# MoE token gather: main-slot and small-slot gathers of the paired turns merged into one set of matmuls over four PSUM banks

A Trainium2 kernel in raw Bass, reviewed for correctness before it was run.

## The reference

~~~python
import jax
import jax.numpy as jnp
from jax import lax
import numpy as np
D_MODEL = 1024
BATCH = 1
SEQ = 256
DEPTH = 2
GRID_W = 64
CTX_LEN = 256
CHUNK = 128
ROWS_PER_CHUNK = CHUNK // GRID_W
A_GROUPS = 4
A_DIM = 128
A_WIDTH = A_GROUPS * A_DIM
B_HEADS = 4
B_DIM = 128
B_WIDTH = B_HEADS * B_DIM
MIX_WIDTH = A_WIDTH + B_WIDTH
REC_HEADS = 8
REC_DK = 128
REC_DV = 128
REC_WIDTH = REC_HEADS * REC_DV
SCAN_CHUNK = 64
D_FF = 2816
N_EXPERTS = 8
TOP_K = 2
D_EXPERT = 3584
EPS = 1e-6
F_FLOOR = 1e-30
kernel_name = 'hybrid_fourier_gmlp_hgrn2_moe_dit'
def rmsnorm(x, gain):
    xf = x.astype(jnp.float32)
    y = xf * lax.rsqrt(jnp.mean(xf * xf, axis=-1, keepdims=True) + EPS)
    return (y * gain.astype(jnp.float32)).astype(x.dtype)
def ada_mod(cond, w, b):
    m = jax.nn.silu(cond) @ w + b
    return jnp.split(m[..., None, :], 6, axis=-1)
def modulate(h, shift, scale):
    return h * (1.0 + scale) + shift
def even_mixer(h, w_in, gmlp_w, gmlp_b, w_out, n_chunks):
    bsz, t, _ = h.shape
    p = h @ w_in
    a = p[..., :A_WIDTH].reshape(bsz, t, A_GROUPS, A_DIM)
    uv = jax.nn.gelu(p[..., A_WIDTH:], approximate=False).reshape(bsz, t, 2, B_HEADS, B_DIM)
    u, v = uv[:, :, 0], uv[:, :, 1]
    ya = jnp.real(jnp.fft.fft2(a.astype(jnp.float32), axes=(1, 3), norm='ortho'))
    vf = v.astype(jnp.float32)
    vn = (vf - jnp.mean(vf, axis=-1, keepdims=True)) * lax.rsqrt(jnp.var(vf, axis=-1, keepdims=True) + EPS)
    vn = vn.reshape(bsz, n_chunks, CHUNK, B_HEADS, B_DIM)
    z = jnp.einsum('hts,bnshc->bnthc', gmlp_w.astype(jnp.float32), vn) + gmlp_b.astype(jnp.float32).T[:, :, None]
    yb = u.astype(jnp.float32) * z.reshape(bsz, t, B_HEADS, B_DIM)
    y = jnp.concatenate([ya.reshape(bsz, t, A_WIDTH), yb.reshape(bsz, t, B_WIDTH)], axis=-1)
    return y.astype(h.dtype) @ w_out
def split_heads(a):
    return a.reshape(a.shape[0], a.shape[1], REC_HEADS, -1)
def hgrn_gates(z, lb):
    lb = lb.reshape(REC_HEADS, REC_DK)
    f = lb + (1.0 - lb) * jax.nn.sigmoid(z)
    log_f = jnp.log(jnp.maximum(f, F_FLOOR))
    k = (1.0 - lb) * jax.nn.sigmoid(-z)
    return k, log_f
def rec_query_gate(p):
    q = jax.nn.silu(split_heads(p[..., :REC_WIDTH].astype(jnp.float32))) * REC_DK ** -0.5
    g = p[..., REC_WIDTH:2 * REC_WIDTH]
    return q, g
def rec_state_inputs(p_state, lb_fwd, lb_bwd):
    zf, zb, i = [split_heads(a.astype(jnp.float32)) for a in jnp.split(p_state, 3, axis=-1)]
    return i, hgrn_gates(zf, lb_fwd), hgrn_gates(zb, lb_bwd)
def gla_scan(q, k, v, log_f, s0):
    bsz, t, nh, _ = q.shape
    nc = t // SCAN_CHUNK
    def chunks(a):
        return a.reshape(bsz, nc, SCAN_CHUNK, nh, a.shape[-1]).transpose(1, 0, 3, 2, 4)
    lower = jnp.tril(jnp.ones((SCAN_CHUNK, SCAN_CHUNK), dtype=bool))[:, :, None]
    def step(s, blk):
        qc, kc, vc, gc = blk
        b = jnp.cumsum(gc, axis=2)
        diff = b[:, :, :, None, :] - b[:, :, None, :, :]
        decay = jnp.where(lower, jnp.exp(jnp.where(lower, diff, 0.0)), 0.0)
        scores = jnp.einsum('bhtd,bhsd,bhtsd->bhts', qc, kc, decay)
        o = scores @ vc + jnp.einsum('bhtd,bhde->bhte', qc * jnp.exp(b), s)
        b_end = b[:, :, -1:, :]
        s_new = jnp.exp(b_end[:, :, 0, :, None]) * s + jnp.einsum('bhsd,bhse->bhde', kc * jnp.exp(b_end - b), vc)
        return s_new, o
    s_fin, o = lax.scan(step, s0, (chunks(q), chunks(k), chunks(v), chunks(log_f)))
    return o.transpose(1, 0, 3, 2, 4).reshape(bsz, t, nh, -1), s_fin
def gla_final_state(k, v, log_f):
    b = jnp.cumsum(log_f, axis=1)
    return jnp.einsum('bthd,bthe->bhde', k * jnp.exp(b[:, -1:] - b), v)
def flip(a):
    return jnp.flip(a, axis=1)
def bidir_scan(q, i, fwd, bwd, s_fwd, s_bwd):
    o_f, sf_out = gla_scan(q, fwd[0], i, fwd[1], s_fwd)
    o_b, sb_out = gla_scan(flip(q), flip(bwd[0]), flip(i), flip(bwd[1]), s_bwd)
    return o_f + flip(o_b), sf_out, sb_out
def rec_output(o, g, gain, w_out, dtype):
    bsz, t = o.shape[:2]
    y = rmsnorm(o, gain.reshape(REC_HEADS, REC_DV)) * jax.nn.silu(split_heads(g.astype(jnp.float32)))
    return y.reshape(bsz, t, REC_WIDTH).astype(dtype) @ w_out
def swiglu(h, w1, w3, w2):
    return (jax.nn.silu(h @ w1) * (h @ w3)) @ w2
def moe_swiglu(h, router_w, w1, w3, w2):
    logits = (h @ router_w).astype(jnp.float32)
    top_v, top_i = lax.top_k(logits, TOP_K)
    top_p = jax.nn.softmax(top_v, axis=-1)
    comb = jnp.sum(jax.nn.one_hot(top_i, N_EXPERTS, dtype=jnp.float32) * top_p[..., None], axis=-2).astype(h.dtype)
    y = jnp.zeros_like(h)
    for e in range(N_EXPERTS):
        y = y + comb[..., e:e + 1] * swiglu(h, w1[e], w3[e], w2[e])
    return y
def setup_inputs(seed: int = 0) -> dict:
    key = jax.random.key(seed)
    ks = jax.random.split(key, 24)
    n_even = (DEPTH + 1) // 2
    n_odd = DEPTH // 2
    def nrm(k, shape, scale):
        return jax.random.normal(k, shape, jnp.float32) * scale
    def gain(k, shape, noise=0.02):
        return 1.0 + nrm(k, shape, noise)
    return {
        'x': nrm(ks[0], (BATCH, SEQ, D_MODEL), 1.0),
        'c': nrm(ks[1], (BATCH, D_MODEL), 1.0),
        'ctx': nrm(ks[2], (BATCH, CTX_LEN, D_MODEL), 1.0),
        'c_ctx': nrm(ks[3], (D_MODEL,), 1.0),
        'w_ada': nrm(ks[4], (DEPTH, D_MODEL, 6 * D_MODEL), 0.5 * D_MODEL ** -0.5),
        'b_ada': nrm(ks[5], (DEPTH, 6 * D_MODEL), 0.02),
        'norm_mix': gain(ks[6], (DEPTH, D_MODEL)),
        'norm_ffn': gain(ks[7], (DEPTH, D_MODEL)),
        'norm_out': gain(ks[8], (D_MODEL,)),
        'w_in_even': nrm(ks[9], (n_even, D_MODEL, A_WIDTH + 2 * B_WIDTH), D_MODEL ** -0.5),
        'gmlp_w': nrm(ks[10], (n_even, B_HEADS, CHUNK, CHUNK), 0.5 * CHUNK ** -0.5),
        'gmlp_b': gain(ks[11], (n_even, B_HEADS, CHUNK)),
        'w_out_even': nrm(ks[12], (n_even, MIX_WIDTH, D_MODEL), MIX_WIDTH ** -0.5),
        'w_in_odd': nrm(ks[13], (n_odd, D_MODEL, 5 * REC_WIDTH), D_MODEL ** -0.5),
        'rec_lb': gain(ks[14], (n_odd, 2, REC_WIDTH), 0.1),
        'rec_norm': gain(ks[15], (n_odd, REC_WIDTH)),
        'w_out_odd': nrm(ks[16], (n_odd, REC_WIDTH, D_MODEL), REC_WIDTH ** -0.5),
        'ffn_w1': nrm(ks[17], (n_even, D_MODEL, D_FF), D_MODEL ** -0.5),
        'ffn_w3': nrm(ks[18], (n_even, D_MODEL, D_FF), D_MODEL ** -0.5),
        'ffn_w2': nrm(ks[19], (n_even, D_FF, D_MODEL), D_FF ** -0.5),
        'router_w': nrm(ks[20], (n_odd, D_MODEL, N_EXPERTS), D_MODEL ** -0.5),
        'moe_w1': nrm(ks[21], (n_odd, N_EXPERTS, D_MODEL, D_EXPERT), D_MODEL ** -0.5),
        'moe_w3': nrm(ks[22], (n_odd, N_EXPERTS, D_MODEL, D_EXPERT), D_MODEL ** -0.5),
        'moe_w2': nrm(ks[23], (n_odd, N_EXPERTS, D_EXPERT, D_MODEL), D_EXPERT ** -0.5),
    }
def reference(x, c, ctx, c_ctx, w_ada, b_ada, norm_mix, norm_ffn, norm_out,
              w_in_even, gmlp_w, gmlp_b, w_out_even,
              w_in_odd, rec_lb, rec_norm, w_out_odd,
              ffn_w1, ffn_w3, ffn_w2, router_w, moe_w1, moe_w3, moe_w2):
    bsz, n_lat, _ = x.shape
    rows = n_lat // GRID_W
    lat_chunks = rows // ROWS_PER_CHUNK
    ctx_chunks = ctx.shape[1] // CHUNK
    lb_soft = jax.nn.softmax(rec_lb.astype(jnp.float32), axis=0)
    lower_bounds = jnp.clip(jnp.cumsum(lb_soft, axis=0) - lb_soft[:1], 0.0, 1.0)
    zero_state = jnp.zeros((bsz, REC_HEADS, REC_DK, REC_DV), jnp.float32)
    xc = ctx
    for layer in range(DEPTH):
        last = layer == DEPTH - 1
        j = layer // 2
        sh_m, sc_m, g_m, sh_f, sc_f, g_f = ada_mod(c, w_ada[layer], b_ada[layer])
        sh_mc, sc_mc, g_mc, sh_fc, sc_fc, g_fc = ada_mod(c_ctx, w_ada[layer], b_ada[layer])
        h = modulate(rmsnorm(x, norm_mix[layer]), sh_m, sc_m)
        if layer % 2 == 0:
            y = even_mixer(h, w_in_even[j], gmlp_w[j], gmlp_b[j], w_out_even[j], lat_chunks)
            if not last:
                hc = modulate(rmsnorm(xc, norm_mix[layer]), sh_mc, sc_mc)
                xc = xc + g_mc * even_mixer(hc, w_in_even[j], gmlp_w[j], gmlp_b[j], w_out_even[j], ctx_chunks)
            x = x + g_m * y
        else:
            lb_f, lb_b = lower_bounds[j, 0], lower_bounds[j, 1]
            w_in = w_in_odd[j]
            hc = modulate(rmsnorm(xc, norm_mix[layer]), sh_mc, sc_mc)
            if last:
                ic, fwc, bwc = rec_state_inputs(hc @ w_in[:, 2 * REC_WIDTH:], lb_f, lb_b)
                s_f = gla_final_state(fwc[0], ic, fwc[1])
                s_b = gla_final_state(flip(bwc[0]), flip(ic), flip(bwc[1]))
            else:
                pc = hc @ w_in
                qc, gc = rec_query_gate(pc)
                ic, fwc, bwc = rec_state_inputs(pc[..., 2 * REC_WIDTH:], lb_f, lb_b)
                oc, s_f, s_b = bidir_scan(qc, ic, fwc, bwc, zero_state, zero_state)
                xc = xc + g_mc * rec_output(oc, gc, rec_norm[j], w_out_odd[j], xc.dtype)
            p = h @ w_in
            q, g = rec_query_gate(p)
            i, fw, bw = rec_state_inputs(p[..., 2 * REC_WIDTH:], lb_f, lb_b)
            o, _, _ = bidir_scan(q, i, fw, bw, s_f, s_b)
            x = x + g_m * rec_output(o, g, rec_norm[j], w_out_odd[j], x.dtype)
        hf = modulate(rmsnorm(x, norm_ffn[layer]), sh_f, sc_f)
        if layer % 2 == 0:
            x = x + g_f * swiglu(hf, ffn_w1[j], ffn_w3[j], ffn_w2[j])
            if not last:
                hfc = modulate(rmsnorm(xc, norm_ffn[layer]), sh_fc, sc_fc)
                xc = xc + g_fc * swiglu(hfc, ffn_w1[j], ffn_w3[j], ffn_w2[j])
        else:
            x = x + g_f * moe_swiglu(hf, router_w[j], moe_w1[j], moe_w3[j], moe_w2[j])
            if not last:
                hfc = modulate(rmsnorm(xc, norm_ffn[layer]), sh_fc, sc_fc)
                xc = xc + g_fc * moe_swiglu(hfc, router_w[j], moe_w1[j], moe_w3[j], moe_w2[j])
    return rmsnorm(x, norm_out)
_drawn_inputs = setup_inputs
def setup_inputs(seed=0):
    import zlib
    import numpy as np
    out = dict(_drawn_inputs(seed))
    spreads = {}
    factors = {'ctx': 8.0,
     'c_ctx': 8.0,
     'norm_mix': 6.547,
     'norm_ffn': 10.754,
     'norm_out': 9.193,
     'gmlp_b': 6.526,
     'rec_norm': 25.106}
    for name, (base, spread) in spreads.items():
        noise = np.random.default_rng([zlib.crc32(name.encode()), seed]).standard_normal(out[name].shape)
        drawn = base * np.exp(spread * noise) if base else spread * noise
        out[name] = jnp.asarray(drawn.astype(out[name].dtype))
    for name, factor in factors.items():
        out[name] = (out[name] * factor).astype(out[name].dtype)
    return out
~~~

## The kernel before

This version passed the check below.

Parts that the change does not touch are left out, as marked.

~~~python
from contextlib import ExitStack
import numpy as np
import concourse.bass as bass
from concourse import mybir
F32 = mybir.dt.float32
F32R = mybir.dt.float32r
U8 = mybir.dt.uint8
U32 = mybir.dt.uint32
I32 = mybir.dt.int32
ALU = mybir.AluOpType
ACT = mybir.ActivationFunctionType
AX = mybir.AxisListType
P = 128
D = 1024
KT = D // P
N_LAT = 256
N_CTX = 256
NT = N_LAT + N_CTX
TT = NT // P
LT = N_LAT // P
A_G = 4
B_H = 4
HEADS = 8
HG = 2
NG = HEADS // HG
G_UNITS = 10
OUT_SLOT = 4
R_W = HEADS * P
D_FF = 2816
N_EXP = 8
D_EXP = 3584
EPS = 1e-6
F_FLOOR = 1e-30
LN_NONE = -100.0
BANK = 512
UNIT = 1024
R = 6
LEAD = 5
FF_COLS = 256
FF_IT = D_FF // FF_COLS
FF_HALF = [(0, 6), (6, FF_IT - 6)]
HID_AHEAD = [{f: (f,) for f in range(4, 12)}, {4: (4,), 5: (5,), 6: (6, 7, 8, 9)}]
CB = D_EXP // BANK
EXP_KT = D_EXP // P
UP_UNITS = CB * 8
EXP_UNITS = UP_UNITS + EXP_KT
U_IN_EVEN = 0
U_OUT_EVEN = U_IN_EVEN + 12
U_FFN = U_OUT_EVEN + 8
U_IN_ODD = U_FFN + FF_IT * 6
U_OUT_ODD = U_IN_ODD + 40
U_MOE = U_OUT_ODD + 8
C_ID, C_ONE, C_IOTA, C_TRI, C_SEL = 0, 128, 256, 384, 512
C_RES = 520
A_THIRDS = 6
A_COLS = 2048
A_SLOTS = 3
A_FFN = {}
# ... lines 59 to 61 left out
A_PE = 4 * KT
A_ACC = A_SLOTS - 1
DFT_CS, DFT_CT, DFT_ST = 0, 256, 768
Y_EVEN, Y_ODD = N_LAT // 2 + 1, N_LAT // 2 - 1
C_DFT = 1280
LEVELS = [1, 2, 4, 8, 16, 32, 64]
C_MASK = len(LEVELS) * P
V_C, V_CC, V_NMIX, V_NFFN, V_NOUT, V_LB, V_RNORM, V_ROWS = 0, 8, 16, 32, 48, 56, 72, 80
SH_M, SC_M, G_M, SH_F, SC_F, G_F = range(6)
ARENA = 14336
X_ROWS = 0
M_A, M_U, M_V, M_ACS, M_GW, M_DFT, M_TMP = 0, 2048, 4096, 6144, 10240, 10752, 12032
MASK_F = 4096
VEC_ROWS, B_ROWS = 12544, 12672
FIRST_INV = 12288
STATS = 13056
GB_ROW = 13312
ADA_ROW = 13824
A_SLOT_AT = [(4096, 9728), (6144, 8192), (6144, 8192), (8192, 10240), (8192, 10240), (8192, 10240)]
NORM_ORDER = [range(KT), (0, 1, 2, 3, 5, 6, 7, 4), (4, 5, 6, 7, 0, 1, 2, 3), range(KT)]
NORM_BANK = [3, 3, 4, 4, 3]
NORM_XC = [None, 0, 0, 4096]
RESID_AT = [0, 0, 16, 24, 32]
NORM_AT = [6144, 8192, 8192, 8192, 8192]
F_HID, F_SIL = 0, 6144
G_LAT = HG * N_LAT
R_KF, R_T, R_KB, R_LF, R_LB, R_V, R_Q, R_G = (G_LAT * k for k in (0, 2, 4, 6, 8, 10, 12, 13))
R_SET = 14 * G_LAT
X_ACC, X_HID, X_SIL, X_Y, X_OUT = 0, 2048, 2560, 3072, 4096
SLOTS = 128
HALF = SLOTS // 2
X_SQ, X_XG = 0, 2048
X_G, X_SPR, X_YS, X_HS, X_SS = 4096, 4608, 5120, 5632, 5888
M_RING = 14
M_SPACE = 6144
QUART = SLOTS // 4
KINDS = "MPSQS"
M_COL = {0: 0, 1: 2, 3: 1}
S_COL = {1: 4, 2: 3, 3: 6, 4: 5, 5: 7}
Q_TURN = KINDS.index("Q")
S_BANK = {"S": 0, "P": 7, "Q": 7}
CAPS = [SLOTS, SLOTS + QUART, SLOTS, HALF, HALF, HALF, QUART, HALF]
FIXED = len(KINDS)
M_TURNS = sum(k != "S" for k in KINDS)
S_TURNS = sum(k != "M" for k in KINDS)
N_OVER = 5
COL_OVER = N_EXP
NO_COL = N_EXP + N_OVER
T_LOOP, T_OVER, T_EXPERT = 0, 1, 2
LEVELS2 = 2 * N_EXP
W_KEY, W_SORT, W_ORD, W_CNT, W_CAP, W_SEL, W_PRE, W_PICK, W_OVER, W_TMP, W_LEFT, W_COMB = (
    X_YS + k for k in (0, 8, 16, 32, 40, 56, 72, 96, 160, 240, 400, 432))
def m_index(tau):
    return sum(k != "S" for k in KINDS[:tau])
def s_index(tau):
    return sum(k != "M" for k in KINDS[:tau])
def steps_of(kind):
    return {"M": [("m", 0), ("m", 1)], "S": [("s", 0), ("s", 1)],
            "Q": [("m", 0), ("m", 1), ("s", 0), ("s", 1)], "P": [("m", 0), ("m", 1), ("s", 0), ("s", 1)]}[kind]
def adds_before(tau):
    return sum(len(steps_of(k)) for k in KINDS[:tau])
def tally(n, per, k):
    if isinstance(n, tuple):
        return n[0] * per + (n[1] * per + k)
    return n * per + k
def unit_order():
    units = []
    for tau, kind in enumerate(KINDS + "S"):
        for v in range(0, EXP_UNITS, 4):
            for part in {"M": "m", "S": "s", "Q": "bs", "P": "ms"}[kind]:
                units += [(tau, part, v + k) for k in range(4)]
    return units
UNITS = unit_order()
M_AT = {(tau, v): n for n, (tau, part, v) in enumerate(UNITS) if part != "s"}
S_AT = {(tau, v): n for n, (tau, part, v) in enumerate(UNITS) if part == "s"}
M_ORDER = [M_AT[tau, v] for tau in range(FIXED) if KINDS[tau] != "S" for v in range(EXP_UNITS)]
def splits_by(tau, v):
    if KINDS[tau] != "S":
        ahead = v + LEAD + 1
        if KINDS[tau] in "QP":
            ahead = min(ahead, 4 * (v // 4 + 2))
        if (KINDS + "S")[tau + 1] == "S":
            ahead = min(ahead, EXP_UNITS)
        return U_MOE + m_index(tau) * EXP_UNITS + ahead
    ahead = max(0, v + LEAD + 1 - EXP_UNITS) if (KINDS + "S")[tau + 1] != "S" else 0
    return U_MOE + m_index(tau) * EXP_UNITS + ahead
def constants():
# ... lines 149 to 172 left out
def build(nc, x, c, ctx_in, c_ctx, w_ada, b_ada, norm_mix, norm_ffn, norm_out, w_in_even, gmlp_wt, gmlp_b,
# ... lines 174 to 176 left out
    with es:
        def sb(name, shape, dt=F32):
            return es.enter_context(nc.sbuf_tensor(name, shape, dt))
        def sem(name):
            return es.enter_context(nc.semaphore(name))
# ... lines 182 to 197 left out
        lb = sb("lb", [P, 16])
        lb1 = sb("lb1", [P, 16])
        lnlb = sb("lnlb", [P, 16])
        eps = sb("eps", [P, 1])
        junk = sb("junk", [P, 1])
        scratch = sb("scratch", [P, A_COLS])
        rt32 = sb("rt32", [P, KT * N_EXP])
        rt_hi = sb("rt_hi", [P, KT * N_EXP], F32R)
        rt_lo = sb("rt_lo", [P, KT * N_EXP], F32R)
        route = sb("route", [P, LT, 64])
        idx = sb("idx", [P, LT, 8], U32)
        rank = sb("rank", [P, LT, NO_COL + 1])
        comb = sb("comb", [P, LT, NO_COL + 1])
        trips = sb("trips", [P, T_EXPERT + NO_COL], I32)
        cnt = sb("cnt", [P, T_EXPERT + NO_COL])
        onehot = sb("onehot", [P, LT, SLOTS], F32R)
        spread = sb("spread", [P, N_LAT], F32R)
        cw = sb("cw", [P, LT])
        cslot = sb("cslot", [P, 1])
        onehot_s = sb("onehot_s", [P, LT, SLOTS], F32R)
        cw_s = sb("cw_s", [P, 2 * LT])
        cslot_s = sb("cslot_s", [P, 2])
        y_hi = sb("y_hi", [P, BANK], F32R)
        y_lo = sb("y_lo", [P, BANK], F32R)
        ps = es.enter_context(nc.psum_tensor("ps", [P, 8, BANK], F32))
        ident = con[:, C_ID:C_ID + P]
        ones = con[:, C_ONE:C_ONE + P]
        iota = con[:, C_IOTA:C_IOTA + P]
        tri = con[:, C_TRI:C_TRI + P]
        def ar(at, n):
            return arena[:, at:at + n]
        gate_bias = ar(GB_ROW, B_H * P)
        stats = ar(STATS, 96).rearrange("p (k s) -> p k s", s=6)
        mv = ar(STATS + 96, 32).rearrange("p (k s) -> p k s", s=2)
        rs = ar(STATS + 128, 16)
# ... lines 233 to 306 left out
            return scratch[:, :] if a == 2 else ar((4096, 10240, None, None, None, 6144, 8192, 4096)[a], A_COLS)
        def square_at(i):
            return ar(X_ROWS + i * NT, NT)
        def ada_slot(a):
            if a < KT:
                return first_slot(a)
            at = A_SLOT_AT[a // KT]
            return scratch[:, :] if ada_place(a) == A_ACC else ar(at[ada_place(a)], A_COLS)
        def moe_slot(n):
            k = n % M_RING
            return raw[:, k, :] if k < R else ar(M_SPACE + (k - R) * UNIT, UNIT)
        def moe_seen(n):
            k = n % M_RING
            earlier = len(range(k, U_MOE, R)) if k < R else 1
            return moe_in[k], 16 * (earlier + n // M_RING + 1)
        hidden_s = scratch[:, 0:EXP_KT * HALF]
        def base(g):
            return g % 2 * R_SET
        def lat(at):
            return ar(at, G_LAT).rearrange("p (h t) -> p h t", h=HG)
        def ctx(at):
            return lat(at + G_LAT)
        def by_head(at):
            return ar(at, 2 * G_LAT).rearrange("p (s h t) -> p h s t", s=2, h=HG)
        turned = scratch[:, 0:2 * G_LAT]
        logits = scratch[0:N_EXP, 0:N_LAT]
        eye = onehot[:, 0, :]
        def tokens(t, kt, n=1):
            return xT[:, kt:kt + n, N_LAT + t * P:N_LAT + (t + 1) * P]
        def gate_temp(g, d):
            return scratch[:, 2 * G_LAT:4 * G_LAT] if d == 1 else ar(base(g) + R_T, 2 * G_LAT)
# ... lines 338 to 506 left out
        def _(pe):
# ... lines 508 to 642 left out
            u = U_OUT_EVEN
            def out_even(n, kk, k, blk, hi, lo):
                a, b, kt = kk * BANK + n * P, kk * BANK + (n + 1) * P, 2 * k + kk
                return three(ps[:, 4 * blk + n, :], hi[:, a:b], lo[:, a:b], hh(kt), hl(kt), kt == 0, kt == KT - 1)
# ... lines 647 to 962 left out
            pe.wait_ge(lg_out, 2)
            pe.matmul(ps[:, 1, 0:8], tri, route[:, 0, 32:40], start=True, stop=True)
            pe.matmul(ps[:, 1, 8:16], tri, route[:, 1, 32:40], start=True, stop=False)
            pe.matmul(ps[:, 1, 8:16], ones, route[:, 0, 32:40], start=False, stop=True)
            pe.matmul(ps[:, 1, 16:24], ones, route[:, 0, 32:40], start=True, stop=False)
            pe.matmul(ps[:, 1, 16:24], ones, route[:, 1, 32:40], start=False, stop=True).then_inc(rk_mm, 1)
            def gather_m(m):
                pe.wait_ge(oh_rdy, tally(m, 1, 1))
                for kt in range(KT):
                    for t in range(LT):
                        i = pe.matmul(ps[:, kt // 4, kt % 4 * P:(kt % 4 + 1) * P],
                                      tokens(t, kt)[:, 0, :], onehot[:, t, :].bitcast(F32),
                                      start=(t == 0), stop=(t == LT - 1))
                    if kt % 4 == 3:
                        i.then_inc(ga_mm, 1)
            def gather_s(s, bank):
                pe.wait_ge(sx_oh, tally(s, 1, 1))
                for kt in range(KT):
                    for t in range(LT):
                        i = pe.matmul(ps[:, bank, kt * HALF:(kt + 1) * HALF],
                                      tokens(t, kt)[:, 0, :],
                                      onehot_s[:, t, 0:HALF].bitcast(F32), start=(t == 0), stop=(t == LT - 1))
                i.then_inc(sx_ga, 1)
            def turn_m(m, cb, adds):
                pe.wait_ge(eu_hid, tally(m, CB, cb + 1))
                if cb == 0:
                    pe.wait_ge(acc_rdy, tally(adds, 2, 1))
                else:
                    pe.wait_ge(et_lo, tally(m, CB, cb))
                for q in range(4):
                    i = pe.transpose(ps[:, 6, q * P:(q + 1) * P], ar(X_HID + q * P, P), ident)
# ... lines 994 to 1053 left out
            def moe_turn(kind, tau, m, s, prev, adds, nxt):
# ... lines 1055 to 1080 left out
                if has_m:
                    pe.wait_ge(ga_lo, 2 * m + 1)
                def x_unit(v):
                    pe.wait_ge(*moe_seen(M_AT[tau, v]))
                    return moe_slot(M_AT[tau, v])
                if has_s:
                    pe.wait_ge(sx_g, tally(s, 1, 1))
                for cb in range(CB):
                    if cb >= 2 and has_m:
# ... lines 1090 to 1092 left out
                    for w in range(2):
# ... lines 1094 to 1096 left out
                        if has_m:
                            bank = (cb % 2, 2)[w] if both else 2 * (cb % 2) + w
                            for k in range(4):
                                if v == 0 and k == 2:
                                    pe.wait_ge(ga_lo, 2 * m + 2)
                                hi, lo = m_unit(v + k)
                                for kk in range(2):
# ... lines 1104 to 1148 left out
                    if cb == 2 and has_m:
                        spread_of(onehot, cw).then_inc(sp_mm, 1)
                    if cb == 2 and kind == "S":
                        spread_of(onehot_s, cw_s).then_inc(sx_sp, 1)
                    if cb == 3 and both:
                        pe.wait_ge(sp_rdy, m + 1)
                        if quart:
                            spread_strips(0).then_inc(qx_sp, 1)
                        else:
                            spread_of(onehot_s, cw_s).then_inc(sx_sp, 1)
                    if cb == 4 and quart:
                        pe.wait_ge(qx_spr, 1)
# ... lines 1161 to 1168 left out
                for cb in range(CB):
# ... lines 1170 to 1190 left out
                    elif has_s:
                        for kt in range(4 * cb, 4 * cb + 4):
                            src = s_unit(UP_UNITS + kt)
                            for j in range(2):
                                i = pe.matmul(ps[64 * j:64 * j + 64, 7 if both else 4, :],
                                              hidden_s[:, kt * HALF:(kt + 1) * HALF], src[:, j * BANK:(j + 1) * BANK],
                                              start=(kt == 0), stop=(kt == EXP_KT - 1), skip_group_check=True)
                            i.then_inc(s_used, 1)
                    if cb == 0:
                        if has_m:
                            turn_m(m, CB - 1, done)
                        if has_s:
                            turn_s(s, CB - 1, 3 if both else 6, done)
                    if cb == 2:
                        next_kind, next_m, next_s = nxt
                        if next_kind != "S":
                            gather_m(next_m)
                        if next_kind != "M":
                            gather_s(next_s, S_BANK[next_kind])
            pe.wait_ge(tk_out, 4)
            warm(3, 1)
            gather_m(0)
            prev = (None, None, None)
            for tau, kind in enumerate(KINDS):
                m, s = m_index(tau), s_index(tau)
                moe_turn(kind, tau, m, s, prev, adds_before(tau - 1) // 2 if tau else 0,
                         ((KINDS + "S")[tau + 1], m_index(tau + 1), s_index(tau + 1)))
                prev = (kind, m, s)
            pe.wait_ge(routed, 1)
            n_loop = pe.value_load(trips[0:1, T_LOOP:T_LOOP + 1], min_val=1, max_val=1 + N_OVER)
            last = adds_before(FIXED - 1) // 2
            with pe.Fori(0, n_loop) as i:
                moe_turn("S", (i, FIXED), None, (i, S_TURNS), ("S", None, (i, S_TURNS - 1)), (i, last),
                         ("S", None, (i, S_TURNS + 1)))
# ... lines 1225 to 1261 left out
        def _(act):
            split = [0]
            def hi(o):
                if o < U_MOE:
                    act.wait_ge(raw_in[slot(o)], 16 * fills(o))
# ... lines 1267 to 1270 left out
                if o >= R:
                    act.wait_ge(pe_used, o - R + 1)
                act.activation(w_hi[:, o % R, :], src, ACT.Copy).then_inc(hi_done, 1)
            def split_to(n):
                while split[0] < n:
                    hi(split[0])
                    split[0] += 1
            def ada_top(t, bank):
                act.wait_ge(ada_used, KT * t + 4)
                act.wait_ge(ada_sel, t)
                act.activation(ar(ADA_ROW, BANK), ps[:, bank, :], ACT.Copy).then_inc(ada_half, 1)
            def square(n, i, width):
                if i >= 2:
# ... lines 1284 to 1305 left out
            def first_hi():
                for kt in range(KT):
                    act.wait_ge(h32_done, kt + 1)
                    act.activation(hh(kt), ar(X_ROWS + kt * NT, NT), ACT.Copy).then_inc(hhi_done, 1)
                    if kt in (1, 4, 6):
                        split_to(split[0] + 1)
# ... lines 1312 to 1318 left out
            for kt in range(KT):
                act.wait_ge(x_tr, kt + 1)
                act.activation(xT[:, kt, :], ps[:, (1 + kt) % 8, :], ACT.Copy).then_inc(x_out, 1)
            act.wait_ge(x_out, 8)
            act.activation(junk[:, :], eps[:, :], ACT.Ln)
# ... lines 1324 to 1331 left out
            act.wait_ge(ada_used, KT)
            act.activation(ar(ADA_ROW, BANK), ps[:, 1, :], ACT.Copy).then_inc(ada_row, 1)
            first_hi()
            split_to(U_IN_EVEN + 4 + LEAD)
# ... lines 1336 to 1348 left out
            for n in range(8):
# ... lines 1350 to 1352 left out
                act.activation(acs[:, 2 * tp:2 * tp + 2, g, :], ps[:, n, :].rearrange("p (t c) -> p t c", t=2),
                               ACT.Copy).then_inc(dft_out, 1)
            def y_high(h):
                act.wait_ge(y32_done, h + 1)
                act.activation(hh(h), ar(M_TMP + h % 2 * NT, NT), ACT.Copy).then_inc(yhi_done, 1)
            for g in range(4):
                act.wait_ge(y_mm, g + 1)
                act.activation(ar(M_A + g * NT, NT), ps[:, g, :], ACT.Copy).then_inc(dft_out, 1)
                if g:
                    y_high(g - 1)
# ... lines 1363 to 1368 left out
            def hidden_hi(f, slot_free=0):
                if slot_free:
                    act.wait_ge(pe_used, slot_free)
                act.activation(s_hi[:, f % 6 * NT:(f % 6 + 1) * NT], ar(F_HID + f * NT, NT), ACT.Copy).then_inc(hidhi, 1)
            u = U_FFN
            for half, (first, count) in enumerate(FF_HALF):
                for it in range(first, first + count):
# ... lines 1376 to 1379 left out
                    if it in (5, 9):
# ... lines 1381 to 1383 left out
                        act.wait_ge(ada_sel, t)
                        act.activation(ar(ADA_ROW, BANK), ps[:, 4 * ((it + 1) % 2) + 3, :], ACT.Copy).then_inc(ada_row, 1)
                    u += 4
                    split_to(u + LEAD)
# ... lines 1388 to 1403 left out
            def gate_out(p, d):
# ... lines 1405 to 1407 left out
                act.activation(by_head(base(p) + (R_LF, R_LB)[d]),
                               ps[:, 2 * d:2 * d + 2, :].rearrange("p h (s t) -> p h s t", s=2),
                               ACT.Copy).then_inc(z_out, 1)
            def gate_soft(p):
                for d in range(2):
# ... lines 1413 to 1425 left out
            def turned_copy(g, d):
                act.wait_ge(c_tr, 2 * g + d + 1)
                if g > 0:
                    act.wait_ge(st_mm, g)
                act.activation(turned[:, d * BANK:(d + 1) * BANK], ps[:, 4, :], ACT.Copy).then_inc(c_cp, 1)
            def states_copy(g):
                act.wait_ge(st_mm, g + 1)
# ... lines 1433 to 1442 left out
            for g in range(-1, NG + 1):
                p, rec, end, proj, late = g + 1, 0 <= g < NG, g > 0, g < NG - 1, int(g == NG - 1)
                for k in range(G_UNITS):
# ... lines 1446 to 1469 left out
                    if k == 5 + late and end:
                        for h in range(HG):
                            n = (g - 1) * HG + h
                            act.wait_ge(r32_done, n + 1)
                            act.activation(s_hi[:, n * N_LAT:(n + 1) * N_LAT],
                                           lat(base(g - 1) + R_T)[:, h, :], ACT.Copy).then_inc(rhi_done, 1)
                    if k == 6 and rec:
                        states_copy(g)
                    if k == 6 and proj:
                        act.wait_ge(pe_used, U_IN_ODD + G_UNITS * p + 6)
                        act.activation(ar(base(p) + R_V, TT * HG * P), ps[:, 0:2, :], ACT.Copy).then_inc(v_rdy, 1)
                    if k == (6 if p else 5) and proj:
                        gate_soft(p)
# ... lines 1483 to 1488 left out
                    split_to(high_parts(g, k))
            act.wait_ge(rt_in, 16)
            act.activation(rt_hi[:, :], rt32[:, :], ACT.Copy).then_inc(rt_hid, 1)
            act.activation(eye, ident, ACT.Copy).then_inc(rt_hid, 1)
            split_to(U_MOE + LEAD - 1)
            norm(3, N_LAT, 1, SH_F, 1)
            for n, (t, kq) in enumerate(((0, 0), (1, 0), (0, 1), (1, 1))):
                act.wait_ge(tk_mm, n + 1)
                act.activation(tokens(t, 4 * kq, 4), ps[:, 4 + 2 * t + kq, :].rearrange("p (k c) -> p k c", k=4),
                               ACT.Copy).then_inc(tk_out, 1)
            act.wait_ge(rt_dif, 1)
            act.activation(route[:, :, 50:51], route[:, :, 50:51], ACT.Exp).then_inc(rt_exp, 1)
            def gather_hi(m):
                for half in range(2):
                    act.wait_ge(ga_mm, tally(m, 2, half + 1))
                    act.activation(s_hi[:, 2048 + half * BANK:2048 + (half + 1) * BANK], ps[:, half, :],
                                   ACT.Copy).then_inc(ga_hi, 1)
            def gathered_s(s, bank):
                act.wait_ge(sx_ga, tally(s, 1, 1))
                act.activation(ar(X_G, KT * HALF), ps[:, bank, :], ACT.Copy).then_inc(sx_g, 1)
            def out_hi(m):
                act.wait_ge(ey32, tally(m, 1, 1))
                for half in range(2):
                    act.activation(y_parts(half)[0], ar(X_Y + half * BANK, BANK), ACT.Copy).then_inc(ey_hi, 1)
            def turned_hi(m, cb):
                act.wait_ge(et_mm, tally(m, CB, cb + 1))
                act.activation(h_hi[:, cb * BANK:(cb + 1) * BANK], ps[:, 6, :], ACT.Copy).then_inc(et_hi, 1)
            def turned_s(s, cb, bank, quart):
                act.wait_ge(sx_mm, tally(s, CB, cb + 1))
                dst = hidden_s[:, cb * 4 * HALF:(cb + 1) * 4 * HALF]
                if quart:
                    dst = dst.rearrange("p (j q c) -> p q j c", j=4, q=2)
                    out_of = ps[:, bank, 0:256].rearrange("p (q j c) -> p q j c", q=2, j=4)
                else:
                    dst = dst.rearrange("p (j q c) -> p q j c", j=2, q=2)
                    out_of = ps[:, bank, 0:256].rearrange("p (q j c) -> p q j c", q=2, j=2)
                act.activation(dst, out_of, ACT.Copy).then_inc(sx_t, 1)
            def moe_turn(kind, tau, m, s, prev, nxt):
                has_m, has_s, both, quart = kind != "S", kind != "M", kind in ("Q", "P"), kind == "Q"
                prev_kind, prev_m, prev_s = prev
                for v in range(EXP_UNITS):
# ... lines 1530 to 1544 left out
                                act.activation(ar(X_SS, 256).rearrange("p (q c) -> p q c", q=2), gate,
                                               ACT.Silu).then_inc(sx_silu, 1)
                            else:
                                gate = ps[:, 3 if both else 2 * (cb % 2), 0:256]
                                act.activation(ar(X_SS, 256), gate, ACT.Silu).then_inc(sx_silu, 1)
                    if v % 8 == 4 and 12 <= v <= UP_UNITS + 4:
                        cb = v // 8 - 1
                        if has_m:
                            turned_hi(m, cb)
                        if has_s:
                            turned_s(s, cb, (5, 3)[cb == CB - 1] if both else 6, quart)
                    if isinstance(tau, int) and both:
                        split_to(min(splits_by(tau, v), U_MOE + len(M_ORDER)))
                    if v == UP_UNITS + 12:
                        next_kind, next_m, next_s = nxt
                        if next_kind != "S":
                            gather_hi(next_m)
                        if next_kind != "M":
                            gathered_s(next_s, S_BANK[next_kind])
            gather_hi(0)
            prev = (None, None, None)
            for tau, kind in enumerate(KINDS):
                m, s = m_index(tau), s_index(tau)
                moe_turn(kind, tau, m, s, prev, ((KINDS + "S")[tau + 1], m_index(tau + 1), s_index(tau + 1)))
                prev = (kind, m, s)
            act.wait_ge(routed, 1)
            n_loop = act.value_load(trips[0:1, T_LOOP:T_LOOP + 1], min_val=1, max_val=1 + N_OVER)
            with act.Fori(0, n_loop) as i:
                moe_turn("S", (i, FIXED), None, (i, S_TURNS), ("S", None, (i, S_TURNS - 1)),
                         ("S", None, (i, S_TURNS + 1)))
            def fin_square(kt):
                act.wait_ge(resid, RESID_AT[4] + kt + 1)
                act.activation(ar(X_SQ + kt * N_LAT, N_LAT), xT[:, kt, 0:N_LAT], ACT.Square).then_inc(fin_sq, 1)
            act.activation(lnlb[:, 2 * LT:2 * LT + 1], eps[:, :], ACT.Sqrt)
# ... lines 1579 to 1593 left out
        def _(dve):
            split = [0]
            seq = [0]
            def link(ins):
                seq[0] += 1
                ins.then_inc(dve_seq, 1)
                dve.wait_ge(dve_seq, seq[0])
            def lo(o):
                src = raw[:, slot(o), :] if o < U_MOE else moe_slot(M_ORDER[o - U_MOE])
                dve.wait_ge(hi_done, o + 1)
                dve.tensor_tensor(w_lo[:, o % R, :], src, w_hi[:, o % R, :].bitcast(F32),
                                  ALU.subtract).then_inc(lo_done, 1)
            def split_to(n):
                while split[0] < n:
# ... lines 1608 to 1634 left out
            def first_norm():
                def lo_h(kt):
                    dve.wait_ge(hhi_done, kt + 1)
                    dve.tensor_tensor(hl(kt), ar(X_ROWS + kt * NT, NT), hh(kt).bitcast(F32),
                                      ALU.subtract).then_inc(h_done, 1)
                dve.wait_ge(coef_rdy, 1)
                for kt in range(KT):
# ... lines 1642 to 1692 left out
            lbv = vT[:, V_LB:V_LB + 16]
            dve.tensor_tensor(lb[:, :], lbv, lbv, ALU.subtract).then_inc(lb_dif, 1)
            dve.wait_ge(lb_exp, 1)
            link(dve.reciprocal(lb1[:, :], lb[:, :]))
# ... lines 1697 to 1728 left out
            for k in range(16):
                vt = ar(M_V + k * P, P)
                dve.tensor_scalar(vt, vt, mv[:, k, 0:1], rs[:, k:k + 1], ALU.subtract, ALU.mult).then_inc(ln_done, 1)
            def y_low(g):
                dve.wait_ge(yhi_done, g + 1)
                dve.tensor_tensor(hl(g), ar(M_TMP + g % 2 * NT, NT), hh(g).bitcast(F32),
                                  ALU.subtract).then_inc(ylo_done, 1)
            def y_whole(g):
                dve.wait_ge(dft_out, 8 + g + 1)
# ... lines 1738 to 1750 left out
            for h in range(4):
# ... lines 1752 to 1759 left out
                dve.tensor_tensor(hl(4 + h), ar(M_TMP + h % 2 * NT, NT), hh(4 + h).bitcast(F32),
                                  ALU.subtract).then_inc(ylo_done, 1)
            split_to(U_OUT_EVEN + 4 + LEAD)
            dve.wait_ge(pe_used, U_OUT_EVEN + 4)
# ... lines 1764 to 1777 left out
            def hidden_lo(f, tile):
                dve.wait_ge(hidhi, tile + 1)
                sl = slice(f % 6 * NT, (f % 6 + 1) * NT)
                dve.tensor_tensor(s_lo[:, sl], ar(F_HID + f * NT, NT), s_hi[:, sl].bitcast(F32),
                                  ALU.subtract).then_inc(hidlo, 1)
            u = U_FFN
            for half, (first, count) in enumerate(FF_HALF):
# ... lines 1785 to 1826 left out
            def gate_logs(p, d):
# ... lines 1828 to 1832 left out
                dve.wait_ge(soft_out, 2 * p + d + 1)
                dve.scalar_tensor_tensor(lfl, lfl, 0.0, gate_temp(p, d), ALU.min, ALU.subtract).then_inc(s_log, 1)
            def gate_floor(p, d):
                dve.wait_ge(f_exp, 2 * p + d + 1)
# ... lines 1837 to 1894 left out
            for g in range(-1, NG + 1):
                p, rec, end, proj, late = g + 1, 0 <= g < NG, g > 0, g < NG - 1, int(g == NG - 1)
                for k in range(G_UNITS):
# ... lines 1898 to 1920 left out
                    if k == 5 + late and end:
                        for h in range(HG):
                            n = (g - 1) * HG + h
                            dve.wait_ge(rhi_done, n + 1)
                            dve.tensor_tensor(s_lo[:, n * N_LAT:(n + 1) * N_LAT], lat(base(g - 1) + R_T)[:, h, :],
                                              s_hi[:, n * N_LAT:(n + 1) * N_LAT].bitcast(F32),
                                              ALU.subtract).then_inc(rlo_done, 1)
                    for d in range(2):
                        if k == (5 if p else 3 + d) and proj:
# ... lines 1930 to 1943 left out
            dve.wait_ge(rt_hid, 1)
            dve.tensor_tensor(rt_lo[:, :], rt32[:, :], rt_hi[:, :].bitcast(F32), ALU.subtract).then_inc(rt_rdy, 1)
            split_to(U_MOE + LEAD - 1)
            norm_coef(1, V_NFFN, SC_F)
# ... lines 1948 to 1961 left out
            link(dve.tensor_copy(route[:, :, 16:18], idx[:, :, 0:2]))
            dve.tensor_tensor(route[:, :, 50:51], route[:, :, 9:10], route[:, :, 8:9], ALU.subtract).then_inc(rt_dif, 1)
            for t in range(LT):
                for k in range(2):
# ... lines 1966 to 2045 left out
            def route_over():
                both = [LT, 2, N_EXP]
                left, weights = (ar(k, LT * LEVELS2).rearrange("p (t x) -> p t x", t=LT) for k in (W_LEFT, W_COMB))
                link(dve.tensor_tensor(left.rearrange("p t (l c) -> p t l c", l=2),
                                       rank[:, :, 0:N_EXP].unsqueeze(2).broadcast_to([P] + both),
                                       by_level(W_CAP).unsqueeze(1).broadcast_to([P] + both), ALU.subtract))
                link(dve.tensor_copy(weights.rearrange("p t (l c) -> p t l c", l=2),
                                     comb[:, :, 0:N_EXP].unsqueeze(2).broadcast_to([P] + both)))
                for full, part in ((rank, left), (comb, weights)):
                    link(dve.tensor_tensor(each_over, pick_over.unsqueeze(1).broadcast_to([P, LT, N_OVER, LEVELS2]),
                                           part.unsqueeze(2).broadcast_to([P, LT, N_OVER, LEVELS2]), ALU.mult))
                    link(dve.tensor_reduce(full[:, :, COL_OVER:NO_COL].unsqueeze(3), each_over, AX.X, ALU.add))
            def gather_lo(m):
                for half in range(2):
                    part = slice(2048 + half * BANK, 2048 + (half + 1) * BANK)
                    dve.wait_ge(ga_hi, tally(m, 2, half + 1))
                    dve.tensor_tensor(s_lo[:, part], ps[:, half, :], s_hi[:, part].bitcast(F32),
                                      ALU.subtract).then_inc(ga_lo, 1)
            def one_hots(col):
                for t in range(LT):
                    dve.tensor_scalar(onehot[:, t, :], iota, rank[:, t, bass.ds(col, 1)] if not isinstance(col, int)
                                      else rank[:, t, col:col + 1], None, ALU.is_equal)
                src = comb[:, :, bass.ds(col, 1)] if not isinstance(col, int) else comb[:, :, col:col + 1]
                dve.tensor_copy(cw[:, :].unsqueeze(2), src).then_inc(oh_rdy, 1)
            def one_hots_s(col, first):
                for t in range(LT):
                    dst = onehot_s[:, t, :].rearrange("p (j c) -> p j c", j=2)
                    dve.tensor_scalar(dst, iota[:, 0:HALF].unsqueeze(1).broadcast_to([P, 2, HALF]), float(first),
                                      rank[:, t, bass.ds(col, 1)] if not isinstance(col, int)
                                      else rank[:, t, col:col + 1], ALU.add, ALU.is_equal)
                src = comb[:, :, bass.ds(col, 1)] if not isinstance(col, int) else comb[:, :, col:col + 1]
                dve.tensor_copy(cw_s[:, 0:LT].unsqueeze(2), src).then_inc(sx_oh, 1)
            def one_hots_q(m_col, s_col):
                for q, (col, first) in enumerate(((m_col, SLOTS), (s_col, 0))):
                    for t in range(LT):
                        dve.tensor_scalar(onehot_s[:, t, q * QUART:(q + 1) * QUART], iota[:, 0:QUART], float(first),
                                          rank[:, t, col:col + 1], ALU.add, ALU.is_equal)
                    i = dve.tensor_copy(cw_s[:, q * LT:(q + 1) * LT].unsqueeze(2), comb[:, :, col:col + 1])
                i.then_inc(sx_oh, 1)
            dve.wait_ge(tk_mm, 4)
            one_hots(0)
# ... lines 2087 to 2103 left out
            def out_lo(m, half):
                yh, yl = y_parts(half)
                dve.wait_ge(ey_hi, tally(m, 2, half + 1))
                dve.tensor_tensor(yl, ar(X_Y + half * BANK, BANK), yh.bitcast(F32), ALU.subtract).then_inc(ey_lo, 1)
            def out_add(what, n, half, adds):
                if what == "m":
# ... lines 2110 to 2115 left out
            def turned_lo(m, cb):
                dve.wait_ge(et_hi, tally(m, CB, cb + 1))
                dve.tensor_tensor(h_lo[:, cb * BANK:(cb + 1) * BANK], ps[:, 6, :],
                                  h_hi[:, cb * BANK:(cb + 1) * BANK].bitcast(F32), ALU.subtract).then_inc(et_lo, 1)
            def moe_turn(kind, tau, m, s, prev, adds, nxt, m_col, s_col):
                has_m, has_s, both, quart = kind != "S", kind != "M", kind in ("Q", "P"), kind == "Q"
# ... lines 2122 to 2227 left out
_INS = ["x", "c", "ctx", "c_ctx", "w_ada", "b_ada", "norm_mix", "norm_ffn", "norm_out", "w_in_even", "gmlp_w",
# ... lines 2229 to 2234 left out
def kernel(**inputs):
# ... lines 2236 to 2239 left out
    for name in _INS:
# ... lines 2241 to 2245 left out
        args.append(nc.dram_tensor(f"in_{name}", a.shape, mybir.dt.from_np(a.dtype), kind="ExternalInput").ap())
    for name, a in zip(("cst", "msk"), constants()):
        arrays[name] = a
        args.append(nc.dram_tensor(name, a.shape, mybir.dt.from_np(a.dtype), kind="ExternalInput").ap())
    args.append(nc.dram_tensor("out", (1, N_LAT, D), F32, kind="ExternalOutput").ap())
# ... lines 2251 to 2253 left out
~~~

## The change

In turns that serve a full block of 128 slots together with a block of 64 slots (kinds P and Q), the gather used to load every token tile twice, once per one-hot matrix. The change lays both one-hot matrices side by side in one tensor `onehots`. A single matmul then gathers 192 columns per token tile, two tiles to a bank over PSUM banks 0 to 3. ScalarE and VectorE read the 128-wide part through strided views, and a new ScalarE copy takes the 64-wide part into `X_G`. The semaphore `sx_ga` now counts only gathers of S turns, and `alone` computes its target.

~~~diff
--- before.py
+++ after.py
@@ -98,9 +98,9 @@
 KINDS = "MPSQS"
 M_COL = {0: 0, 1: 2, 3: 1}
 S_COL = {1: 4, 2: 3, 3: 6, 4: 5, 5: 7}
 Q_TURN = KINDS.index("Q")
-S_BANK = {"S": 0, "P": 7, "Q": 7}
+BOTH = SLOTS + SLOTS // 2
 CAPS = [SLOTS, SLOTS + QUART, SLOTS, HALF, HALF, HALF, QUART, HALF]
 FIXED = len(KINDS)
 M_TURNS = sum(k != "S" for k in KINDS)
 S_TURNS = sum(k != "M" for k in KINDS)
@@ -123,8 +123,13 @@
 def tally(n, per, k):
     if isinstance(n, tuple):
         return n[0] * per + (n[1] * per + k)
     return n * per + k
+def alone(s):
+    pairs = sum(k in "PQ" for k in KINDS)
+    if isinstance(s, tuple):
+        return s[0] + (s[1] + 1 - pairs)
+    return s + 1 - sum(k in "PQ" for k in KINDS.replace("M", "")[:s])
 def unit_order():
     units = []
     for tau, kind in enumerate(KINDS + "S"):
         for v in range(0, EXP_UNITS, 4):
@@ -209,13 +214,13 @@
         rank = sb("rank", [P, LT, NO_COL + 1])
         comb = sb("comb", [P, LT, NO_COL + 1])
         trips = sb("trips", [P, T_EXPERT + NO_COL], I32)
         cnt = sb("cnt", [P, T_EXPERT + NO_COL])
-        onehot = sb("onehot", [P, LT, SLOTS], F32R)
+        onehots = sb("onehots", [P, LT, 2 * SLOTS], F32R)
+        onehot, onehot_s = onehots[:, :, 0:SLOTS], onehots[:, :, SLOTS:]
         spread = sb("spread", [P, N_LAT], F32R)
         cw = sb("cw", [P, LT])
         cslot = sb("cslot", [P, 1])
-        onehot_s = sb("onehot_s", [P, LT, SLOTS], F32R)
         cw_s = sb("cw_s", [P, 2 * LT])
         cslot_s = sb("cslot_s", [P, 2])
         y_hi = sb("y_hi", [P, BANK], F32R)
         y_lo = sb("y_lo", [P, BANK], F32R)
@@ -318,8 +323,14 @@
         def moe_seen(n):
             k = n % M_RING
             earlier = len(range(k, U_MOE, R)) if k < R else 1
             return moe_in[k], 16 * (earlier + n // M_RING + 1)
+        def both_rows(a, b):
+            return ps[:, a:b, 0:2 * BOTH].rearrange("p b (k c) -> p b k c", k=2)
+        def gathered(m, half):
+            if m == 0:
+                return ps[:, half, :].rearrange("p (k c) -> p k c", k=4)
+            return both_rows(2 * half, 2 * half + 2)[:, :, :, 0:SLOTS]
         hidden_s = scratch[:, 0:EXP_KT * HALF]
         def base(g):
             return g % 2 * R_SET
         def lat(at):
@@ -974,8 +985,18 @@
                                       tokens(t, kt)[:, 0, :], onehot[:, t, :].bitcast(F32),
                                       start=(t == 0), stop=(t == LT - 1))
                     if kt % 4 == 3:
                         i.then_inc(ga_mm, 1)
+            def gather_both(m, s):
+                pe.wait_ge(oh_rdy, m + 1)
+                pe.wait_ge(sx_oh, s + 1)
+                for kt in range(KT):
+                    for t in range(LT):
+                        i = pe.matmul(ps[:, kt // 2, kt % 2 * BOTH:(kt % 2 + 1) * BOTH],
+                                      tokens(t, kt)[:, 0, :], onehots[:, t, 0:BOTH].bitcast(F32),
+                                      start=(t == 0), stop=(t == LT - 1))
+                    if kt % 4 == 3:
+                        i.then_inc(ga_mm, 1)
             def gather_s(s, bank):
                 pe.wait_ge(sx_oh, tally(s, 1, 1))
                 for kt in range(KT):
                     for t in range(LT):
@@ -1202,12 +1223,12 @@
                         if has_s:
                             turn_s(s, CB - 1, 3 if both else 6, done)
                     if cb == 2:
                         next_kind, next_m, next_s = nxt
-                        if next_kind != "S":
-                            gather_m(next_m)
-                        if next_kind != "M":
-                            gather_s(next_s, S_BANK[next_kind])
+                        if next_kind == "S":
+                            gather_s(next_s, 0)
+                        else:
+                            gather_both(next_m, next_s)
             pe.wait_ge(tk_out, 4)
             warm(3, 1)
             gather_m(0)
             prev = (None, None, None)
@@ -1500,12 +1521,18 @@
             act.activation(route[:, :, 50:51], route[:, :, 50:51], ACT.Exp).then_inc(rt_exp, 1)
             def gather_hi(m):
                 for half in range(2):
                     act.wait_ge(ga_mm, tally(m, 2, half + 1))
-                    act.activation(s_hi[:, 2048 + half * BANK:2048 + (half + 1) * BANK], ps[:, half, :],
+                    dst = s_hi[:, 2048 + half * BANK:2048 + (half + 1) * BANK]
+                    act.activation(dst.rearrange("p (k c) -> p k c", k=4) if m == 0 else
+                                   dst.rearrange("p (b k c) -> p b k c", b=2, k=2), gathered(m, half),
                                    ACT.Copy).then_inc(ga_hi, 1)
+            def gathered_both(m):
+                act.wait_ge(ga_mm, 2 * m + 2)
+                act.activation(ar(X_G, KT * HALF).rearrange("p (b k c) -> p b k c", b=4, k=2),
+                               both_rows(0, 4)[:, :, :, SLOTS:], ACT.Copy).then_inc(sx_g, 1)
             def gathered_s(s, bank):
-                act.wait_ge(sx_ga, tally(s, 1, 1))
+                act.wait_ge(sx_ga, alone(s))
                 act.activation(ar(X_G, KT * HALF), ps[:, bank, :], ACT.Copy).then_inc(sx_g, 1)
             def out_hi(m):
                 act.wait_ge(ey32, tally(m, 1, 1))
                 for half in range(2):
@@ -1556,12 +1583,13 @@
                     if isinstance(tau, int) and both:
                         split_to(min(splits_by(tau, v), U_MOE + len(M_ORDER)))
                     if v == UP_UNITS + 12:
                         next_kind, next_m, next_s = nxt
-                        if next_kind != "S":
+                        if next_kind == "S":
+                            gathered_s(next_s, 0)
+                        else:
                             gather_hi(next_m)
-                        if next_kind != "M":
-                            gathered_s(next_s, S_BANK[next_kind])
+                            gathered_both(next_m)
             gather_hi(0)
             prev = (None, None, None)
             for tau, kind in enumerate(KINDS):
                 m, s = m_index(tau), s_index(tau)
@@ -2057,11 +2085,15 @@
                     link(dve.tensor_reduce(full[:, :, COL_OVER:NO_COL].unsqueeze(3), each_over, AX.X, ALU.add))
             def gather_lo(m):
                 for half in range(2):
                     part = slice(2048 + half * BANK, 2048 + (half + 1) * BANK)
+                    lo, hi = s_lo[:, part], s_hi[:, part].bitcast(F32)
+                    if m:
+                        lo, hi = (x.rearrange("p (b k c) -> p b k c", b=2, k=2) for x in (lo, hi))
+                    else:
+                        lo, hi = (x.rearrange("p (k c) -> p k c", k=4) for x in (lo, hi))
                     dve.wait_ge(ga_hi, tally(m, 2, half + 1))
-                    dve.tensor_tensor(s_lo[:, part], ps[:, half, :], s_hi[:, part].bitcast(F32),
-                                      ALU.subtract).then_inc(ga_lo, 1)
+                    dve.tensor_tensor(lo, gathered(m, half), hi, ALU.subtract).then_inc(ga_lo, 1)
             def one_hots(col):
                 for t in range(LT):
                     dve.tensor_scalar(onehot[:, t, :], iota, rank[:, t, bass.ds(col, 1)] if not isinstance(col, int)
                                       else rank[:, t, col:col + 1], None, ALU.is_equal)
~~~

## The check

The check is the build for the chip, then a run in the instruction-level simulator with its race detector on. The run must end, and the outputs must be finite and agree with the reference within bounds. The ways it can end:

A. it passes
B. a data race: two accesses to the same memory (SBUF, PSUM or DRAM) that nothing orders, a PSUM bank conflict among them
C. a semaphore race: a wait that different increments can meet, or an increment or clear that is not ordered with a wait and can change what the wait sees
D. deadlock or hang: instructions wait on each other for ever, whether the build finds the cycle, the simulator stops, or the run times out
E. NaN or inf turns up in an output or on the way
F. wrong values: finite, but they differ from the reference by more than the check allows
G. a read of memory that was never written or still holds another tile's data, or an access out of bounds
H. the build refuses the kernel: no space, an operand or instruction that the hardware rules do not allow, or a check of the builder such as low-precision accumulation
I. the chip stops the program with an error

## The review, before the run

**Which turns change.** With `KINDS = "MPSQS"`, `gather_both` runs in turn 0 (M, next P) as `(1, 0)` and in turn 2 (S, next Q) as `(2, 2)`. Every other next turn is S, so `gather_s(next_s, 0)` covers it. Neither caller is a paired turn, so the uses of banks 3 and 7 specific to paired turns do not apply there.

**Banks 0-3 free before the gather.** In M the up products use `2 * (cb % 2) + w`, which is all four banks. `turn_m(m, CB - 1, done)` at down `cb == 0` waits `eu_hid` for all seven blocks, so they have been read. In S the same holds through `turn_s`. Transposes use bank 6 and the S down product bank 4. The M down banks are not shown. They are most likely 4 and 5, since `turned_s` moves from bank 5 to bank 3 for the last block of a paired turn.

**Banks 0-3 free before the next turn.** Half 0 is banks 0-1 and half 1 is banks 2-3, but the new copy reads all four. `pe.wait_ge(sx_g, tally(s, 1, 1))` stands before the up loop, so that copy has finished before PE overwrites bank 0. `ga_lo >= 2m+1` covers bank 0. `ga_lo >= 2m+2` comes at `v == 0 and k == 2`, before bank 2 (`w == 1`), and before bank 3 if the hidden S block follows the M block. Safe.

**PE against readers during the gather.** `ga_mm` rises after `kt == 3` and `kt == 7`. ScalarE reads banks 0-1 while PE writes 2-3.

**Accumulation.** The groups in one bank run one after another. A later `start` clears only bits of a closed group. 2 × 192 = 384 columns fit in 512, and columns 384-511 are never read.

**Counts.**
- `ga_mm` reaches 2, 4 and 6, against waits of `2m+1` and `2m+2`.
- `sx_ga` becomes 1, 2, 3 for s = 1, 3, 4. `alone` gives 2-1, 4-2 and 5-2. In the loop, PE makes it 4+i and `alone((i, 5))` is i+4.
- `sx_g` still rises once per S index.
- A hidden waiter on `sx_ga` would break, but its natural consumer is only `gathered_s`.

**One-hots.** `gather_both` waits `oh_rdy >= m+1` and `sx_oh >= s+1`. `onehots[:, t, 0:BOTH]` is 128 columns plus the first 64 of `onehot_s`. That is the first copy in P and the two 32-wide strips in Q, matching the old `0:HALF`. Requiring both before the first matmul would deadlock only if VectorE built the small one-hots after `gather_lo`; that order is not shown, but it is unlikely.

**Layouts.** `both_rows` yields kt = 2b + k, and the destinations split as `(b k c)` with the same order, both for 128-wide parts and for `X_G` (4·2·64 = 512). Patterns have three free dimensions, as existing operands do. Two-bank PSUM reads already exist (`ps[:, 0:2, :]`). SBUF use is unchanged, and disjoint column ranges keep the two views apart.

**Numerics.** The products are the same fp32 one-hot products. The hi/lo split is unchanged.

**Least trusted: `gathered_both` beside `gather_lo`.** ScalarE starts the four-bank copy right after `gather_hi` half 1, waiting only on `ga_mm`. The same `ga_hi` increment releases VectorE to read banks 2-3. Nothing orders these reads. The addresses are disjoint (columns 0-127 and 128-191 of each 192) and neither side writes, so this is no data race in the ordinary sense. The Trainium skill's page "PSUM — Partial Sum Buffer" does state that ScalarE and VectorE reads of one bank and quadrant collide on silicon. Previously bank 7 kept them apart. Whether the detector counts two reads as a conflict decides the outcome. A detector that needs at least one write stays silent. A wait on `ga_lo >= 2m+2` before the copy would remove the exposure.

Chances: A 62%, B 23%, C 1%, D 4%, E 1%, F 3%, G 1%, H 4%, I 1%.

Forecast: A

## The result

The version failed with a data race.

~~~text
PsumBankConflict: PSUM bank conflict (core 0): Activation READ(ps) and the earlier DVE READ(ps) both use PSUM bank 0, partitions 0-31, and nothing orders them: the earlier instruction is DVE instruction #872 and engine Activation is only synchronized with DVE instructions through #865. Two engines may not access one 2048-byte PSUM bank within the same 32-partition quadrant at the same time, reads included and whether or not their bytes overlap (here partitions 0-127 on DVE and 0-127 on Activation): the bank is one single-ported RAM per partition and the hardware does not arbitrate. On trn2 the NEFF runs to completion and NRT reports TRAINIUM_NC_ERROR_TYPE_PSUM_COLLISION (NRT_EXEC_COMPLETED_WITH_ERR, code 1004), a colliding read can return corrupted data and a colliding Activation or DVE write is mostly dropped; measured for every pairing of a PE write, an Activation read or write and a DVE read or write in one block, clean across quadrants and across banks. Order the two with a semaphore wait, or put them on different banks. (neuron-cc's scheduler fences such pairs, in a pass concourse does not run; Tile serializes the accesses to each PSUM bank.)
Prior Instruction I-18533 : DVE TensorTensor wait:S[ga_hi]>=3 out=[dt.float32r@s_lo_set+2048:[[3072, 128], [1, 512]]] in=[dt.float32@ps_set:[[4096, 128], [512, 2], [192, 2], [1, 128]], dt.float32@s_hi_set+2048:[[3072, 128], [1, 512]]] op=AluOpType.subtract  update:S[ga_lo]++1
Current Instruction I-16143 : ACT Activation wait:S[ga_mm]>=4 out=[dt.float32@arena_set+4096:[[14336, 128], [1, 512]]] in=[dt.float32@ps_set+128:[[4096, 128], [512, 4], [192, 2], [1, 64]], 0, 1, 0] func=ActivationFunctionType.Copy  update:S[sx_g]++1
~~~

## The repair

A later version passed the same check. Against the failing version:

~~~diff
--- before.py
+++ after.py
@@ -1521,19 +1521,19 @@
             act.activation(route[:, :, 50:51], route[:, :, 50:51], ACT.Exp).then_inc(rt_exp, 1)
             def gather_hi(m):
                 for half in range(2):
                     act.wait_ge(ga_mm, tally(m, 2, half + 1))
                     dst = s_hi[:, 2048 + half * BANK:2048 + (half + 1) * BANK]
                     act.activation(dst.rearrange("p (k c) -> p k c", k=4) if m == 0 else
                                    dst.rearrange("p (b k c) -> p b k c", b=2, k=2), gathered(m, half),
                                    ACT.Copy).then_inc(ga_hi, 1)
             def gathered_both(m):
-                act.wait_ge(ga_mm, 2 * m + 2)
+                act.wait_ge(ga_lo, 2 * m + 2)
                 act.activation(ar(X_G, KT * HALF).rearrange("p (b k c) -> p b k c", b=4, k=2),
                                both_rows(0, 4)[:, :, :, SLOTS:], ACT.Copy).then_inc(sx_g, 1)
             def gathered_s(s, bank):
                 act.wait_ge(sx_ga, alone(s))
                 act.activation(ar(X_G, KT * HALF), ps[:, bank, :], ACT.Copy).then_inc(sx_g, 1)
             def out_hi(m):
                 act.wait_ge(ey32, tally(m, 1, 1))
                 for half in range(2):
                     act.activation(y_parts(half)[0], ar(X_Y + half * BANK, BANK), ACT.Copy).then_inc(ey_hi, 1)
~~~

## Why

The fault is that `gathered_both` reads four PSUM banks on ScalarE while `gather_lo` may still be reading the same banks on VectorE, and nothing orders the two.

Before the change they could not meet. `S_BANK = {"S": 0, "P": 7, "Q": 7}` put the small gather of a paired turn in bank 7, while `gather_lo` read banks 0 and 1. The change packs both gathers into banks 0 to 3, at 192 columns per `kt`. `gathered(m, half)` takes columns 0-127 of each group, and `both_rows(0, 4)[:, :, :, SLOTS:]` takes columns 128-191 of the same groups in the same banks.

The tool's numbers fix the trip. ScalarE's wait `ga_mm>=4` is `2 * m + 2` with m = 1, and VectorE's wait `ga_hi>=3` is `tally(1, 2, 1)`. So this is the gather traced in turn 0 (M) for turn 1 (P), and the VectorE instruction is half 0.

The order on the engines is as follows.

- ScalarE runs `gather_hi(1)`. Half 0 waits `ga_mm` >= 3 and raises `ga_hi` to 3. Half 1 waits `ga_mm` >= 4 and raises it to 4. The next instruction is the copy of `gathered_both`, whose only wait, `ga_mm` >= 4, has already been met by half 1.
- VectorE runs `gather_lo(1)`. Half 0 is released at `ga_hi` 3 and reads banks 0-1. Half 1 is released at `ga_hi` 4 and reads banks 2-3.

Neither VectorE read is known to be finished when the copy starts. The `ga_hi` edge runs from ScalarE to VectorE, and `ga_mm` comes from PE. The copy's shown code has no wait on `ga_lo`, the semaphore that VectorE's reads raise. The tool therefore finds ScalarE synchronized with VectorE only through #865, while the half 0 read is #872.

The bytes are disjoint and both accesses read. The rule covers a whole bank within a 32-partition quadrant, so the message says "reads included and whether or not their bytes overlap". The tool stops at bank 0. By the code, half 1 on banks 2-3 has the same gap, and so does m = 2 before the Q turn. No run shows either pair reported.

The repair changes one line: `act.wait_ge(ga_mm, 2 * m + 2)` becomes `act.wait_ge(ga_lo, 2 * m + 2)`. `gather_lo` raises `ga_lo` twice per m, so its value 2m+2 (4 for m = 1, 6 for m = 2) means both VectorE reads have completed. The copy then has banks 0-3 without VectorE in them, whichever half was the late one.

Dropping the `ga_mm` wait loses nothing. `ga_lo` at 2m+2 needs `ga_hi` at 2m+2, which needs `ga_mm` at 2m+2. PE's later overwrite of the banks is still held by `pe.wait_ge(sx_g, tally(s, 1, 1))`.

This orders the real accesses, so it is a cure and does not merely silence the check. The repaired version passed with every other line of the change in place. `gather_both`, the joined `onehots`, `alone` and the reshaped views in `gather_hi` and `gather_lo` therefore needed no repair. Of these, `gather_both` bears on the fault, since it puts both gathers in the shared banks and so makes the missing order count.

What the evidence does not settle is which VectorE instruction #865 is, and how the cost of waiting for VectorE compares with using separate banks.

## On a chip

It would be able to do harm: the Trainium skill's page "PSUM — Partial Sum Buffer" reports that ScalarE and VectorE reads which overlap on one bank and 32-partition quadrant raise `PSUM_COLLISION` (status 1004) and mostly return wrong data, even at disjoint columns. The code lets the two reads start close together, but how often they would overlap on silicon was not run.

## The review in hindsight

The review named the cause and the repair but forecast A, with B at 23%. Under "Least trusted" it found that "Nothing orders these reads", that ScalarE and VectorE reads of one bank collide on silicon, and that "A wait on `ga_lo >= 2m+2` before the copy would remove the exposure". The passing version used exactly that wait.

The step that went wrong is the weight given to "A detector that needs at least one write stays silent". The review left open whether the detector counts two reads as a conflict, and the forecast then bet that it does not. The hardware rule the review had just cited makes no exception for reads, and ending B of the check names a PSUM bank conflict among the data races. The old `S_BANK` entry of 7 for P and Q, which the review also noticed, shows that the choice of bank, not a wait, had kept the two reads apart.

The trace was also narrower than the code. It tied only banks 2-3 to the increment that releases VectorE. The half 0 read of banks 0-1 is released one increment earlier and is just as unordered with a copy that reads all four banks. It is the pair the tool reported.

## What to carry to other kernels

When a change packs results that used to sit in different PSUM banks into shared ones, list every access to each bank by engine and find a semaphore edge between each two accesses on different engines, two reads included. An edge between the same engines for another access does not count unless it also orders these two: here `ga_hi` already ran from ScalarE to VectorE, but `gather_hi` raises it before the copy. Disjoint columns do not help: the Trainium skill's PSUM page and the tool's message both state the rule per bank and 32-partition quadrant, reads against reads included. A wait on the producer orders a reader after the writer and says nothing about the other reader. Wait on the semaphore that the other reader raises when it has finished, with the count for all its parts.
